# A change to a kernel

A Trainium2 kernel in raw Bass. Each change is traced through the code before it is run; then its result is given, and at the end why.

## The inputs

From the reference program:

~~~python
D_MODEL = 1024
BATCH = 1
SEQ = 256
DEPTH = 1
CHUNK = 64
D_POOL = D_MODEL // 2
POOL_WINDOWS = (2, 4, 8, 16)
POOL_GROUPS = len(POOL_WINDOWS)
POOL_GROUP_DIM = D_POOL // POOL_GROUPS
D_CONV = D_MODEL // 2
CONV_WIDTH = 3
D_IN = D_POOL + 3 * D_CONV + 2 * D_MODEL
N_KEYS = 128
N_EXPERTS = N_KEYS * N_KEYS
PEER_HEADS = 8
PEER_QUERY_DIM = 256
PEER_HALF = PEER_QUERY_DIM // 2
PEER_TOPK = 16
PEER_TOKEN_BLOCK = 128
RMS_EPS = 1e-6
DEPTH_2 = 2
N_A_LAYERS = DEPTH_2 // 2
N_B_LAYERS = DEPTH_2 - N_A_LAYERS
MEM_LEN = 256
MEM_HEADS = 4
MEM_HEAD_DIM = 64
MEM_W = MEM_HEADS * MEM_HEAD_DIM
MIX_W = D_MODEL
MAIN_W = MIX_W - MEM_W
GLA_HEADS = 4
GLA_DV = MAIN_W // GLA_HEADS
GLA_DK = GLA_DV // 2
GLA_RANK = 16
GLA_GATE_NORM = 16.0
GLA_CHUNK = 16
NSA_HEADS = 12
NSA_GROUPS = 4
NSA_HEAD_DIM = MAIN_W // NSA_HEADS
NSA_REP = NSA_HEADS // NSA_GROUPS
CMP_BLOCK = 32
CMP_STRIDE = 16
CMP_HIDDEN = 128
SEL_BLOCK = 64
SEL_TOPK = 16
WINDOW = 512
Q_BLOCK = 64
REL_BUCKETS = 32
def setup_inputs(seed=0):
    out = dict(first_inputs(seed))
    for name, value in second_inputs(seed + 1).items():
        if name != "x":
            out[name + "_2"] = value
    return out
def setup_inputs(seed=0):
    import zlib
    import numpy as np
    out = dict(_drawn_inputs(seed))
    spreads = {}
    factors = {'pool_scale': 3.101,
     'norm_mix_2': 5.157,
     'norm_mem_2': 8.0,
     'norm_ffn_2': 4.96,
     'conv_b_2': 8.0,
     'gla_b_gate_2': 8.0,
     'gla_out_norm_2': 8.0,
     'kv_norm_2': 8.0,
     'cmp_pos_2': 20.031,
     'cmp_b1_2': 200.0,
     'cmp_b2_2': 200.0,
     'final_norm_2': 22.917,
     'rel_bias_2': 3.903}
    for name, (base, spread) in spreads.items():
        noise = np.random.default_rng([zlib.crc32(name.encode()), seed]).standard_normal(out[name].shape)
        drawn = base * np.exp(spread * noise) if base else spread * noise
        out[name] = jnp.asarray(drawn.astype(out[name].dtype))
    for name, factor in factors.items():
        out[name] = (out[name] * factor).astype(out[name].dtype)
    return out
~~~

## The kernel

This version passes the check below. Parts that the changes do not touch are left out, as marked.

~~~python
import concourse.bass as bass
from concourse import mybir
from contextlib import ExitStack
S = 256
D = 1024
KT = D // 128
TT = S // 128
HEADS, TOPK, NKEYS = 8, 16, 128
UNITS = TT * HEADS
NBUF = 8
DEEP = 4
PAIRS = TOPK // 2
RING = 4
SLOT = 24 * 128
FT = 2816 // 128
PLAIN = 3
SEVEN = FT - PLAIN
GH, DK, DV = 4, 96, 192
LEVELS = 9
NC = (S - 32) // 16 + 1
# ... lines 21 to 28 stand in the diff
for _name, _c, _w in STREAM:
    SLOT0[_name] = _n
    _n += _c
GROUPS = [("mean_x", 1, DVE_), ("wina", 4, ACT_), ("mean_mem", 1, DVE_), ("bias", 2, ACT_), ("poolmap", 2, ACT_), ("mix", 8, DVE_),
          ("wout", 4, DVE_), ("mean_ffn", 1, DVE_), ("wqa", 1, DVE_), ("scores_a", 1, ACT_), ("woutb", 3, DVE_),
          ("wqb", 1, ACT_), ("scores_b", 1, ACT_), ("woutc", 1, DVE_), ("wqc", 1, ACT_), ("mean_ffn1", 1, DVE_), ("scores_c", 1, ACT_),
          ("wq3", 1, ACT_), ("scores_3", 1, ACT_), ("wq4", 1, ACT_), ("wqb1", 1, ACT_), ("scores_4", 1, ACT_),
          ("wq5", 1, ACT_), ("wqc1", 1, ACT_), ("scores_5", 1, ACT_), ("wq6", 1, ACT_), ("wqa1", 1, ACT_), ("scores_6", 1, ACT_),
# ... lines 37 to 46 stand in the diff
          ("wout1", 4, DVE_), ("mean_f1", 1, DVE_), ("ffn1", PLAIN, DVE_), ("mean_out", 1, DVE_)]
GROUP0, TAKER, TAKEN = {}, [], []
for _name, _c, _e in GROUPS:
    GROUP0[_name] = len(TAKER)
# ... lines 51 to 88 left out
CST = {}
_n = 0
for _name, _w in [("g_mix", 8), ("ident", 128), ("mean_d", 128), ("mean_dv", 128), ("iota", 16), ("seen", 2), ("flips", 6 * NC), ("own", 6)]:
    CST[_name] = _n
    _n += _w
CST_W = _n
class Steps:
    def __init__(self, eng, sem):
        self.eng, self.sem, self.n, self.at = eng, sem, 0, None
# ... lines 98 to 100 left out
    def join(self):
        self.eng.wait_ge(self.sem, self.n if self.at is None else self.at + (self.n - self.n0))
    def body(self, i, first, each):
        self.n0, self.each = self.n, each
        self.at = (i - first) * each + self.n
# ... lines 106 to 108 left out
        self.at = None
def program(nc, a, out):
# ... lines 111 to 114 left out
    with ctx:
        def sb(name, shape, dt=f32):
            return ctx.enter_context(nc.sbuf_tensor(name, shape, dt))
        def sem(name):
            return ctx.enter_context(nc.semaphore(name))
        wring = sb("wring", [128, RING, SLOT])
        xT = sb("xT", [128, KT, S])
        hT = sb("hT", [128, KT, S])
        cst = sb("cst", [128, CST_W])
# ... lines 124 to 127 left out
        eps = sb("eps", [128, 1])
        rstd = sb("rstd", [128, S])
# ... lines 130 to 133 left out
        def phase(at=0):
            free["at"] = at
        def take(*shape, rows=128):
            n = 1
            for d in shape:
                n *= d
            o = free["at"]
            free["at"] += n
            assert free["at"] <= AW, free["at"]
            v = arena[0:rows, o:o + n]
            if len(shape) == 2:
                v = v.rearrange("p (a b) -> p a b", b=shape[1])
            if len(shape) == 3:
                v = v.rearrange("p (a b c) -> p a b c", b=shape[1], c=shape[2])
            if len(shape) == 4:
                v = v.rearrange("p (a b c d) -> p a b c d", b=shape[1], c=shape[2], d=shape[3])
            return v
        def C(name, w, rows=128):
            return cst[0:rows, CST[name]:CST[name] + w]
        def P(name, i=0, w=1, rows=128):
            return prm[0:rows, PRM[name] + i:PRM[name] + i + w]
# ... lines 155 to 206 left out
        peer_o = arena[:, 0:TT * D].rearrange("p (a b) -> p a b", b=D)
        xgm = arena[:, 2048:4096].rearrange("p (k t) -> p k t", t=S)
        sq_both, sq_fin = memn
        phase()
# ... lines 211 to 217 stand in the diff
        reset = take(2, GH * S, rows=DK)
        xg = take(GH, S, rows=DK)
        ge = take(GH, S, rows=DK)
        cs = [take(GH, S, rows=DK) for _ in range(2)]
        dec = [take(GH, S, rows=DK) for _ in range(3)]
        qe = [take(GH, S, rows=DK) for _ in range(2)]
# ... lines 224 to 237 stand in the diff
        xgF = take(KT, S)
        phase()
# ... lines 240 to 256 left out
        kvc = take(4, S)
# ... lines 258 to 289 left out
        bank = [ctx.enter_context(nc.psum_tensor(f"bank{b}", [128, 512], f32)) for b in range(4)]
        wide = ctx.enter_context(nc.psum_tensor("wide", [128, 4, 512], f32))
# ... lines 292 to 298 left out
        w_full = [sem(f"w_full{r}") for r in range(RING)]
        d_full = [sem(f"d_full{r}") for r in range(RING)]
        group_full = sem("group_full")
        freed = {ACT_: sem("freed_by_act"), DVE_: sem("freed_by_dve")}
# ... lines 303 to 305 left out
        rooted = sem("rooted")
# ... lines 307 to 315 left out
        g_full = [sem(f"g_full{b}") for b in range(NBUF)]
        dots, gelu, wts, diags, v_used = sem("dots"), sem("gelu"), sem("wts"), sem("diags"), sem("v_used")
# ... lines 318 to 323 stand in the diff
        a_s, a_m, a_e, a_p, a_t, a_c, a_o, a_done = [sem(n) for n in (
            "att_scores", "att_max", "att_exp", "att_probs", "att_turned", "att_probsT", "att_sum", "att_out")]
# ... lines 326 to 349 left out
        def _(sp):
            sp.dma_start(cst[:, 0:8], a["cst"][:, 0:8]).then_inc(g_mix_in, 16)
# ... lines 352 to 355 left out
            for name, slots, width in STREAM:
                n0 = SLOT0[name]
                def load(slot, s, more=0):
# ... lines 359 to 365 left out
                    sp.dma_start(wring[:, (n0 + s) % RING, 0:width], a[name][slot]).then_inc(w_full[(n0 + s) % RING], 16)
                if name in ("ffn0", "ffn1"):
                    layer = int(name == "ffn1")
                    def load_up(s):
# ... lines 370 to 372 left out
                        sp.dma_start(wring[:, r, 0:2048], a[name][s][:, 0:2048]).then_inc(w_full[r], 16)
                    def load_down(s):
                        if s >= RING:
                            sp.wait_ge(f_down, layer * (FT - 1) + s - RING + 1)
                        elif layer:
                            sp.wait_ge(f_sum, 4)
                        else:
                            sp.wait_ge(group_full, USED[n0 + s - RING][1])
                        r = (n0 + s) % RING
                        sp.dma_start(wring[:, r, 2048:SLOT], a[name][s][:, 2048:SLOT]).then_inc(d_full[r], 16)
# ... lines 383 to 391 left out
                if name == "win":
                    for s in range(RING):
                        if s:
                            load(s, s)
                        if s == 0:
                            sp.dma_start(cst[:, 8:], a["cst"][:, 8:]).then_inc(loaded, 16)
# ... lines 398 to 401 left out
                    for r in range(2):
                        sp.dma_start(wring[:, r, 2048:SLOT], a["keys"][:, r]).then_inc(ends_in, 16)
                    for r in range(2):
                        sp.dma_start(wring[:, 2 + r, 2048:SLOT], a["wqa"][:, r]).then_inc(ends_in, 16)
# ... lines 406 to 415 left out
            for n in range(4):
                sp.wait_ge(normed, 8 * 10 + 2 * n + 2)
                sp.dma_start(out[:, 2 * n:2 * n + 2, :], hT[:, 2 * n:2 * n + 2, :]).then_inc(stored, 16)
            sp.wait_ge(stored, 64)
        @block.gpsimd
        def _(pool):
# ... lines 422 to 440 left out
            def weight_sums(layer, n):
# ... lines 442 to 446 left out
                pool.wait_ge(w_full[r % RING], 16 * (r // RING + 1))
# ... lines 448 to 456 left out
            def hidden_sums(layer, norms):
                b11, b12, b21, b22 = [hT[:, 4 * kh:4 * kh + 4, 128 * t:128 * t + 128] for kh in range(2) for t in range(2)]
                t1, t2, t3, t4 = [hsum[:, q] for q in range(4)]
                pool.wait_ge(normed, norms)
# ... lines 461 to 472 left out
            rows = a["rows"].tensor
# ... lines 474 to 561 left out
        def _(act):
            steps = Steps(act, sact)
            def copy(o, i, scale=1.0, func=ACT.Copy, bias=None):
                kw = {"bias": bias} if bias is not None else {}
                return nc.scalar.activation(o, i, func, scale=scale, **kw)
            def full(stage, i=0):
                act.wait_ge(group_full, GROUP0[stage] + i + 1)
                return bank[(GROUP0[stage] + i) % 4]
            def halves(b, rows=128):
                return b[0:rows, :].rearrange("p (a t) -> p a t", a=2)
# ... lines 572 to 575 left out
            def root(stage, i=0, rows=128, n=S):
                b = full(stage, i)[0:rows, 0:n]
                copy(b, b, func=ACT.Sqrt, bias=eps[0:rows]).then_inc(rooted, 1)
# ... lines 579 to 626 left out
            def queries(h, b):
                copy(qTa[:, 2 * h:2 * h + 2, :], halves(b)).then_inc(freed[ACT_], 1)
# ... lines 629 to 638 left out
            def memory(i):
                dst = memv[:, i // 2] if i % 2 else memk[:, i // 2]
                copy(dst, halves(full("memkv", i))).then_inc(freed[ACT_], 1)
            def both(t, k):
                return copy(sq_both[:, k, 128 * t:128 * t + 128], xT[:, k, 128 * t:128 * t + 128], func=ACT.Square,
                            scale=fin[:, 1, k:k + 1])
# ... lines 645 to 673 left out
            def keep_head(stage, h):
                copy(scores.rearrange("p (t h) n -> p t h n", t=TT)[:, :, h, :], halves(full(stage))).then_inc(freed[ACT_], 1)
# ... lines 676 to 684 left out
            for u in range(UNITS):
                k = u % DEEP
                for p in range(PAIRS):
                    n = u * PAIRS + p
                    if n == UNITS * PAIRS - 1:
                        for e in range(2):
# ... lines 691 to 694 left out
                            copy(diag[:, n % 4, e, :], ident, scale=wv[:, k, 2 * p + e:2 * p + e + 1]).then_inc(diags, 1)
# ... lines 696 to 704 left out
                    if u == HEADS and p == 0:
                        act.wait_ge(v_used, HEADS * TOPK)
                        copy(peer_o[:, 0, 0:512], wide[:, 2, :]).then_inc(peer_out, 1)
# ... lines 708 to 711 left out
            copy(peer_o[:, 1, 0:512], wide[:, 2, :]).then_inc(low_out, 1)
# ... lines 713 to 717 left out
            def expo(J):
# ... lines 719 to 721 left out
                for j in range(2):
                    src = wide[:, J % 2, j * S:(j + 1) * S]
# ... lines 724 to 728 left out
            def turned(J):
# ... lines 730 to 732 left out
                copy(Pt[:, J % 2], wide[:, 2, :].rearrange("p (a b) -> p a b", b=128)).then_inc(a_c, 1)
            def summed(J):
# ... lines 735 to 737 left out
                lo = 64 * (h % 2)
                copy(mo[lo:lo + 64, h // 2, :], wide[lo:lo + 64, 3, 0:S]).then_inc(a_done, 1)
            def decay(n):
# ... lines 741 to 743 left out
                copy(dec[n % 3], dec[n % 3], func=ACT.Exp, scale=-1.0 / 16).then_inc(g_exp, 1)
            def keep_v(i):
# ... lines 746 to 752 stand in the diff
            copy(glr, b[0:16, 0:S]).then_inc(freed[ACT_], 1)
            b = full("gla_qk0")
            act.wait_ge(scaled0, 2)
            copy(gq[:, 0:2, :], halves(b, DK), scale=float(DK) ** -0.5).then_inc(freed[ACT_], 1)
            for h in range(GH):
# ... lines 758 to 763 left out
            root("mean_fin")
            steps.join()
            act.wait_ge(freed[ACT_], TAKEN[GROUP0["gla_gate"] + 1])
            steps(copy(ge, xg, func=ACT.Abs))
            steps.join()
# ... lines 769 to 781 stand in the diff
            expo(1)
            keep_v(1)
# ... lines 784 to 797 left out
            summed(3)
            keep_v(3)
# ... lines 800 to 812 stand in the diff
                def lin(j, k):
                    act.wait_ge(group_full, j + (g0 + 1))
# ... lines 815 to 830 left out
                def silu(j, k):
                    act.wait_ge(f_conv, j + (k0 + 1))
                    copy(fsa[:, k % 2, :], fy[:, k % 2, 0, :], func=ACT.Silu).then_inc(f_silu, 1)
                def keep_product(j):
# ... lines 835 to 838 left out
                    copy(p1s, bank[(g0 + 3) % 4][:, 0:128]).then_inc(kept, 1)
# ... lines 840 to 875 left out
            for i in range(2):
                act.wait_ge(scaled, 4 + i + 1)
                copy(kvc[:, 2 * i:2 * i + 2, :], halves(full("kvc", i))).then_inc(freed[ACT_], 1)
            copy(nmq, halves(full("nsamq")), scale=0.125).then_inc(freed[ACT_], 1)
            copy(ngl, full("nsagl")[:, 0:72].rearrange("p (t g) -> p t g", t=TT), func=ACT.Sigmoid).then_inc(freed[ACT_], 1)
# ... lines 881 to 889 left out
            def queries1(i):
                copy(nq[:, 2 * i:2 * i + 2, :], halves(full(f"nsaq{i}")), scale=0.125).then_inc(freed[ACT_], 1)
            def keep_kv(i):
                copy(ksw[:, i] if i < 2 else vsw[:, i - 2], halves(full(f"kvs{i}"))).then_inc(freed[ACT_], 1)
# ... lines 894 to 900 left out
            def nsa_turned(J):
# ... lines 902 to 905 left out
                copy(nP[:, J % 2, 0:blocks, :], wide[:, 2, 0:blocks * 128].rearrange("p (a b) -> p a b", b=128)).then_inc(n_c, 1)
            def nsa_summed(J):
                m, base, tt = NSA[J]
                lo = 64 * base
# ... lines 910 to 950 left out
        def _(dve):
            steps = Steps(dve, sdve)
            V = nc.vector
            def full(stage, i=0):
                dve.wait_ge(group_full, GROUP0[stage] + i + 1)
                return bank[(GROUP0[stage] + i) % 4]
            def halves(b, rows=128):
                return b[0:rows, :].rearrange("p (a t) -> p a t", a=2)
            def norm(stage, src, outs):
# ... lines 960 to 978 left out
            def scale(stage, i=0):
# ... lines 980 to 1005 left out
            src = zp[0]
            for g in range(4):
# ... lines 1008 to 1013 left out
                src = dst
# ... lines 1015 to 1124 left out
            def join():
                steps.join()
                dve.sem_inc(fence["dve"])
            def select(u, step):
                k = u % DEEP
                t, h = divmod(u, HEADS)
                src = [scores[:, u, p * NKEYS:(p + 1) * NKEYS] for p in range(2)]
# ... lines 1132 to 1189 left out
            def weigh(u):
                k = u % DEEP
                for r in range(TOPK):
# ... lines 1193 to 1195 left out
                    V.tensor_tensor_reduce(out=G[:, n % NBUF, 0:D], in0=G[:, n % NBUF, 0:D],
                                           in1=wide[:, 0:2, :].rearrange("p a b -> p (a b)"),
                                           scale=1.0, scalar=0.0, op0=ALU.mult, op1=ALU.add,
# ... lines 1199 to 1231 left out
            def keep_sum(t):
                dve.wait_ge(v_used, HEADS * TOPK * (t + 1))
                V.tensor_copy(peer_o[:, t, 512:1024], wide[:, 3, :]).then_inc(peer_out, 1)
            def add_back(n, b):
# ... lines 1236 to 1239 left out
                if n < 2:
                    dve.drain().then_inc(freed[DVE_], 1)
# ... lines 1242 to 1261 left out
            for n in range(2, 4):
                dve.wait_ge(turned_back, n - 1)
                add_back(n, wide[:, n - 2, :])
                gain0(n)
            inverse("mean_mix0")
            b = full("gla_lr")
# ... lines 1268 to 1273 stand in the diff
            dve.wait_ge(late, 32)
            steps(V.scalar_tensor_tensor(out=xg, in0=xg, scalar=0.0, in1=ge, op0=ALU.min, op1=ALU.subtract))
            steps.join()
# ... lines 1277 to 1287 stand in the diff
            def keep_pairs(level):
                for t in range(TT if level < LEVELS - 1 else 1):
                    bv = full(f"gla_p{level}", t)[:].rearrange("p (h q) -> p h q", h=GH)
                    if level == 0:
                        ins = V.tensor_tensor(pairs[:, t], bv, ident.unsqueeze(1).broadcast_to([128, GH, 128]), ALU.mult)
                    elif level == LEVELS - 1:
                        ins = V.tensor_copy(pairs[:, 2], bv)
                    else:
                        dve.wait_ge(freed[DVE_], TAKEN[GROUP0[f"gla_p{level - 1}"] + t])
                        ins = V.copy_predicated(pairs[:, t], lvmask[:, level - 1, :].bitcast(u32).unsqueeze(1).broadcast_to(
                            [128, GH, 128]), bv)
                    ins.then_inc(freed[DVE_], 1)
            def maxi(J):
# ... lines 1301 to 1303 left out
                src = wide[:, J % 2, :].rearrange("p (a s) -> p a s", a=2)
# ... lines 1305 to 1307 left out
                V.tensor_reduce(m[:, J % 2, :], src, X, ALU.max, negate=True).then_inc(a_m, 1)
# ... lines 1309 to 1339 left out
            for n in range(6, LEVELS - 1):
                decayed(n)
# ... lines 1342 to 1365 stand in the diff
            finish(hT, xT, P("norm_ffn", 0, 8))
            scale("ffn0", 1)
            def ffn(stage, layer):
                g0, k0 = GROUP0[stage], layer * FT
                d0 = TAKEN[g0] - 1
                wcol = PRM["ffn_w"] + layer * 132
                def tap(j, k, tap_, c):
# ... lines 1373 to 1379 left out
                    src = bank[(g0 + k) % 4][:, c * S:c * S + S - sh] if plain else fu[:, k % 2, c, 0:S - sh]
                    return V.scalar_tensor_tensor(out=fy[:, k % 2, c, sh:S], in0=src, scalar=w_,
                                                  in1=fy[:, k % 2, c, sh:S], op0=ALU.mult, op1=ALU.add)
                def hidden(j, k):
                    dve.wait_ge(f_silu, j + (k0 + 1))
                    if not isinstance(j, int) or j >= 2:
                        dve.wait_ge(f_down, j + (layer * (FT - 1) - 1))
# ... lines 1387 to 1391 left out
                def tile(j):
                    far_taps(j, j)
                    steps.join()
                    tap(j, j, 1, 0).then_inc(f_conv, 1)
                    tap(j, j, 1, 1).then_inc(freed[DVE_], 1)
                    dve.wait_ge(freed[DVE_], j + (d0 + 1))
                    hidden(j, j)
                def seven(j, k, before=None):
                    n, m0 = j - PLAIN, layer * SEVEN
                    b1, b2, b3, b4 = [bank[(g0 + q) % 4] for q in (3, 0, 1, 2)]
                    def join(o, product_, own, i, after=0):
                        dve.wait_ge(prod, n * 7 + (7 * m0 + product_))
                        if after:
                            dve.wait_ge(joined, n * 7 + (7 * m0 + after))
                        V.tensor_tensor(o, own, i, ALU.add).then_inc(joined, 1)
# ... lines 1407 to 1436 left out
                tap(FT - 1, FT - 1, 1, 0).then_inc(f_conv, 1)
# ... lines 1438 to 1456 left out
            dve.wait_ge(freed[ACT_], TAKEN[GROUP0["nsagl"]])
# ... lines 1458 to 1465 left out
            V.tensor_tensor(hb, b[:, 0:136].rearrange("p (k n) -> p k n", k=2)[:, :, 16], P("cmp_b1", 0, 2), ALU.add).then_inc(c_b, 1)
# ... lines 1467 to 1470 left out
            for base in range(2):
                lo = 64 * base
# ... lines 1473 to 1475 left out
            V.tensor_tensor(v90, b[0:6 * NC, 64:192].rearrange("p (g d) -> p g d", g=2),
                            P("cmp_b2v", 0, 64, rows=6 * NC).unsqueeze(1).broadcast_to([6 * NC, 2, 64]), ALU.add)\
                .then_inc(freed[DVE_], 1)
            dve.wait_ge(freed[DVE_], TAKEN[GROUP0["cmp_out"]])
# ... lines 1480 to 1489 left out
            V.tensor_tensor(cE, sv, cm.unsqueeze(2).broadcast_to([128, 24, NC]), ALU.add).then_inc(c_e, 1)
            dve.drain().then_inc(freed[DVE_], 1)
# ... lines 1492 to 1501 left out
            V.tensor_tensor(cE, cE, cr.unsqueeze(2).broadcast_to([128, 24, NC]), ALU.mult).then_inc(c_p, 1)
# ... lines 1503 to 1545 left out
        def _(pe):
            MM = nc.tensor.matmul
            def begin(stage, i=0):
                g = GROUP0[stage] + i
                if g >= 4:
                    pe.wait_ge(freed[TAKER[g - 4]], TAKEN[g - 4])
                return bank[g % 4]
            def slot(name, i):
                n = SLOT0[name] + i
                pe.wait_ge(w_full[n % RING], 16 * (n // RING + 1))
                return wring[:, n % RING, :]
# ... lines 1557 to 1581 left out
            def project(w, src, b, rows=128, tiles=2, kt=KT, width=None, norms=None):
                width = width or rows
                for m in range(tiles):
                    for k in range(kt):
                        if norms is not None and m == 0:
                            pe.wait_ge(normed, norms + k + 1)
                        ins = MM(b[0:rows, m * S:(m + 1) * S], w[:, (m * kt + k) * width:(m * kt + k) * width + rows],
                                 src[:, k, :], start=k == 0, stop=k == kt - 1)
                return ins
            def done(ins, stage=None):
                ins.then_inc(group_full, 1)
# ... lines 1593 to 1600 left out
            def win_seven(n):
# ... lines 1602 to 1624 left out
                else:
                    pe.wait_ge(freed[DVE_], TAKEN[GROUP0["mean_mem"]])
# ... lines 1627 to 1663 left out
            def tokens(w, src, b, t, ms=(0, 1), norms=None):
                for m in ms:
                    for k in range(KT):
                        if norms and m == 0:
                            pe.wait_ge(normed, norms + k + 1)
# ... lines 1669 to 1704 left out
            def between(u, p):
# ... lines 1706 to 1748 left out
                elif u == UNITS - 1 and p == 0:
                    pe.wait_ge(gained0, 8)
# ... lines 1751 to 1757 stand in the diff
                    ins = nc.tensor.transpose(b[:, k * 128:(k + 1) * 128],
                                              peer_o[:, t, (4 * k4 + k) * 128:(4 * k4 + k + 1) * 128], ident)
# ... lines 1760 to 1766 left out
            def lead(stage, b, w, rows, m, t):
                for k in range(KT):
                    if t and stage == "gla_lr":
                        pe.wait_ge(gained0, 8 + k + 1)
                    ins = MM(b[0:rows, m * S + 128 * t:m * S + 128 * t + 128],
                             w[:, (m * KT + k) * rows:(m * KT + k + 1) * rows], xgm[:, k, 128 * t:128 * t + 128],
                             start=k == 0, stop=k == KT - 1)
                return ins
# ... lines 1775 to 1786 left out
            pe.wait_ge(freed[DVE_], TAKEN[GROUP0["wqa"]])
# ... lines 1788 to 1831 left out
            back(2, wide[:, 0, :]).then_inc(turned_back, 1)
            pe.wait_ge(peer_out, 3)
            back(3, wide[:, 1, :]).then_inc(turned_back, 1)
# ... lines 1835 to 1844 stand in the diff
                b = begin(f"gla_v{i}")
                for k in range(KT):
                    ins = MM(b[:, 0:384], hT[:, k, t * 128:(t + 1) * 128], w[:, k * 384:(k + 1) * 384],
# ... lines 1848 to 1854 stand in the diff
                    pe.wait_ge(g_qk, level)
                kk, qq = (gk, gq) if level == 0 else (ke[(level - 1) % 2], qe[(level - 1) % 2])
# ... lines 1857 to 1863 left out
            def give():
                pe.wait_ge(a_done, JOBS0.stop)
                pe.wait_ge(freed[ACT_], TAKEN[GROUP0["gla_v3"]])
# ... lines 1867 to 1886 stand in the diff
                layer, kind, h, tt = JOBS[J]
                _, _, _, _, _, _, mq = job_bufs(layer)
                if J - 2 >= (0 if layer == 0 else JOBS1.start):
                    pe.wait_ge(a_m, J - 1)
                    pe.wait_ge(a_e, J - 1)
                for j in range(2):
                    lo = 64 * (h % 2)
# ... lines 1894 to 1920 left out
            for h in range(GH):
                if h % 2 == 0:
                    b = begin("gla_gate", h // 2)
                ins = MM(b[0:DK, (h % 2) * S:(h % 2 + 1) * S], P("w_gate_up", DK * h, DK, rows=16), glr, start=True, stop=True)
                if h % 2:
                    done(ins)
            b = begin("mean_fin")
            pe.wait_ge(fin_done, 8)
# ... lines 1929 to 1939 stand in the diff
            score(0)
            score(1)
            pair(2)
            gla_v(1)
# ... lines 1944 to 1961 left out
            gla_g(0)
            give()
# ... lines 1964 to 1982 stand in the diff
                    MM(wide[:, n, :], zero[:, 0:128], zero[:], start=True, stop=False)
                def up(j, mean=None):
                    b = begin(stage, j)
                    w = slot(stage, j)
                    done(raw(w, xgF, b, gains, mean) if j < 2 else project(w, hT, b))
                def up_seven(j, k):
# ... lines 1989 to 2000 left out
                    if isinstance(j, int):
                        pe.wait_ge(w_full[r % RING], 16 * (r // RING + 1))
                    else:
                        pe.wait_ge(w_full[r % RING], up_seven.i * 16 + 16 * (r // RING + 1))
# ... lines 2005 to 2010 left out
                    if not later:
                        pe.wait_ge(h_sums, 4 * layer + 4)
                        pe.wait_ge(freed[DVE_], TAKEN[g0 + 2])
# ... lines 2014 to 2029 left out
                def down(j, k, last=False):
                    pe.wait_ge(f_hid, j + (k0 + 1))
                    pe.wait_ge(d_full[(n0 + k) % RING], down_loads(k) if isinstance(j, int) else up_seven.i * 16 + down_loads(k))
# ... lines 2033 to 2042 left out
                pe.wait_ge(normed, norms)
# ... lines 2044 to 2068 left out
            pe.wait_ge(freed[ACT_], TAKEN[GROUP0["nsamq"]])
# ... lines 2070 to 2093 left out
            def nsa_score(J):
                m, base, tt = NSA[J]
                lo, w = 64 * base, 128 * (tt + 1)
# ... lines 2097 to 2135 left out
            def wout1(n, half):
# ... lines 2137 to 2142 left out
                src = naT[:, k, :] if k < 6 else moT1[:, k - 6, :]
# ... lines 2144 to 2173 left out
            pe.wait_ge(freed[DVE_], TAKEN[GROUP0["cmp_out"]])
# ... lines 2175 to 2213 left out
def pack(w, width=128):
    kt, nt = w.shape[0] // 128, w.shape[1] // width
    t = w.reshape(kt, 128, nt, width).transpose(2, 1, 0, 3).reshape(nt // 2, 2, 128, kt * width)
    return t.transpose(0, 2, 1, 3).reshape(nt // 2, 128, 2 * kt * width)
def moving(w):
    return w.reshape(w.shape[0] // 128, 128, -1).transpose(1, 0, 2).reshape(1, 128, -1)
def layout(i):
    import numpy as np
    f = np.float32
    cat = np.concatenate
    col = lambda v: v.reshape(-1, 128).T
    L = {}
# ... lines 2226 to 2231 left out
    wq = pack(i["w_q"][0])
    L["wqa"], L["wq"] = wq[0].reshape(128, 2, 1024), wq[[1, 2, 5, 6, 7]]
    L["wq3"], L["wq4"] = wq[3].reshape(128, 2, 1024), wq[4].reshape(128, 2, 1024)
    L["keys"] = i["sub_keys"][0].transpose(3, 0, 1, 2).reshape(128, 2, 1024)
# ... lines 2236 to 2251 stand in the diff
        L[f"ffn{l}"] = cat([ab, down.reshape(FT, 128, D)], 2)
    kv = i["w_kv_shared_2"].reshape(D, 6, 256)
    L["kvc"] = cat([pack(kv[:, n]) for n in (0, 1)])
    L["kvs"] = cat([pack(kv[:, n]) for n in (2, 4)] + [moving(kv[:, n]) for n in (3, 5)])
# ... lines 2256 to 2267 left out
    def put(name, v):
        p[0:v.shape[0], PRM[name]:PRM[name] + v.shape[1]] = v
# ... lines 2270 to 2274 left out
    put("kv_norm", col(i["kv_norm_2"]))
    put("final_norm", col(i["final_norm_2"]))
    put("pool_scale", col(i["pool_scale"][0]))
    put("conv_w", i["conv_w"][0].reshape(3, 4, 128).transpose(2, 1, 0).reshape(128, 12))
# ... lines 2279 to 2285 stand in the diff
    put("group_w", i["pool_group_w"][0].transpose(1, 0, 2).reshape(128, 512))
    put("cmp_w2k", np.tile(i["cmp_w2_2"][0], (1, 2)))
    put("cmp_w2v", i["cmp_w2_2"][1])
    put("w_gate_up", i["gla_w_gate_up_2"][0])
# ... lines 2290 to 2305 left out
    L["invcnt"] = np.tile(np.stack([1.0 / np.minimum(t + 1, w) for w in (2, 4, 8, 16)]).astype(f)[None], (128, 1, 1))
    L["reset"] = np.tile(np.stack([np.arange(GH * S) % n != 0 for n in (16, S)]).astype(f)[None], (DK, 1, 1))
# ... lines 2308 to 2319 left out
def kernel(**inputs):
# ... lines 2321 to 2327 left out
    a["rows"] = nc.dram_tensor("rows_dram", (12, 896), f32, kind="Internal").ap()
# ... lines 2329 to 2334 left out
~~~

## The check

Each version is built for the chip and then run in the instruction-level simulator with its race detector on. The run must end, and the outputs must be finite and agree with the reference within bounds. A version can fail by a data race, a semaphore race, a deadlock, NaN or inf, wrong values, a read of memory that it has not written, or a refusal by the build. The simulator fills memory that was never written with NaN and refuses most reads of bytes that still belong to an earlier tile.

## Change 1, to the kernel above

~~~diff
--- before.py
+++ after.py
@@ -21,8 +21,8 @@
 EPS = 1e-6
 ACT_, DVE_ = "act", "dve"
 STREAM = [("win", 16, 2048), ("mix", 4, 2048), ("wout", 4, 2048), ("wq", 5, 2048),
-          ("memkv", 4, 2048), ("glalr", 1, 128), ("glaqk", 4, 1536), ("glamq", 1, 2048), ("glav", 2, 3072), ("glag", 4, 1536),
-          ("wout0", 4, 2560), ("ffn0", FT, 3072), ("kvc", 2, 2048), ("nsamq", 1, 2048), ("nsagl", 1, 288), ("nsaq", 3, 2048), ("kvs", 4, 2048),
+          ("memkv", 4, 2048), ("glalr", 1, 128), ("glaqk", 3, 2048), ("glamq", 1, 2048), ("glav", 2, 3072), ("glag", 3, 2048),
+          ("wout0", 4, 2048), ("ffn0", FT, 3072), ("kvc", 2, 2048), ("nsamq", 1, 2048), ("nsagl", 1, 288), ("nsaq", 3, 2048), ("kvs", 4, 2048),
           ("wout1", 4, 2048), ("ffn1", FT, 3072)]
 SLOT0 = {}
 _n = 0
@@ -37,10 +37,10 @@
           ("wq7", 1, ACT_), ("scores_ab1", 1, ACT_), ("scores_7", 1, ACT_), ("scores_c1", 1, ACT_),
           ("memkv", 4, ACT_),
           ("peer_back", 2, DVE_), ("gla_lr", 1, ACT_), ("mean_mix0", 1, DVE_), ("gla_qk0", 1, ACT_),
-          ("gla_gate", 2, ACT_), ("mean_fin", 1, DVE_), ("gla_qk1", 3, ACT_), ("gla_p0", 2, DVE_), ("gla_v0", 1, ACT_), ("gla_mq", 1, ACT_), ("gla_p1", 2, DVE_),
+          ("gla_gate", 2, ACT_), ("mean_fin", 1, DVE_), ("gla_qk1", 2, DVE_), ("gla_v0", 1, ACT_), ("gla_p0", 2, DVE_), ("gla_mq", 1, ACT_), ("gla_p1", 2, DVE_),
           ("gla_p2", 2, DVE_), ("gla_v1", 1, ACT_), ("gla_p3", 2, DVE_), ("gla_p4", 2, DVE_), ("gla_v2", 1, ACT_), ("gla_p5", 2, DVE_),
           ("gla_p6", 2, DVE_), ("gla_v3", 1, ACT_), ("gla_p7", 2, DVE_), ("gla_p8", 1, DVE_), ("gla_g0", 1, ACT_), ("gla_g1", 1, ACT_),
-          ("gla_ms", 2, DVE_), ("gla_g2", 1, ACT_), ("gla_g3", 1, ACT_), ("wout0", 4, DVE_),
+          ("gla_ms", 2, ACT_), ("gla_g2", 1, ACT_), ("wout0", 4, DVE_),
           ("mean_f0", 1, DVE_), ("ffn0", PLAIN, DVE_), ("mean_kv", 1, DVE_), ("kvc", 2, ACT_), ("nsamq", 1, ACT_), ("nsagl", 1, ACT_),
           ("cmp_hid", 1, ACT_), ("nsaq0", 1, ACT_), ("cmp_out", 1, DVE_), ("nsaq1", 1, ACT_), ("nsaq2", 1, ACT_),
           ("kvs0", 1, ACT_), ("cmp_s", 1, DVE_), ("kvs1", 1, ACT_), ("kvs2", 1, ACT_), ("cmp_pT", 1, ACT_), ("kvs3", 1, ACT_),
@@ -211,7 +211,8 @@
         sqC = take(KT, S)
         gq = take(GH, S, rows=DK)
         gk = take(GH, S, rows=DK)
-        gg = take(2 * GH, S, rows=DK)
+        gg = take(6, S)
+        moT = take(2, S)
         gmq = take(2, S)
         glr = take(S, rows=16)
         gv = take(TT, GH * DV)
@@ -224,14 +225,13 @@
         ke = [take(GH, S, rows=DK) for _ in range(2)]
         lvmask = take(LEVELS - 2, 128)
         pairs = take(3, GH, 128)
-        rinv = take(GH, S, rows=DK)
-        moT = take(2, S)
+        rinv = take(GH, S)
+        gout = take(6, S)
         attE = take(2, 2, S)
         attP = take(2, 4, 128)
         attm = take(2, 2)
         atts = take(2, 2)
         attr = take(2, 2)
-        gout = sqC[0:DK]
         phase(AW - KT * S)
         sqF = take(KT, S)
         phase(KT * S)
@@ -318,6 +318,7 @@
         peer_out = sem("peer_out")
         v_low, low_out, turned_back = sem("v_low_half"), sem("low_half_out"), sem("turned_back")
         gained0, scaled0, sq_done, fin_done = sem("gained_mix0"), sem("scaled_mix0"), sem("squares_both"), sem("squares_fin")
+        qk_kept = sem("qk_whole_heads_kept")
         onehot_in, bias_dram = sem("onehot_in"), sem("bias_dram")
         g_l, g_cs, g_dif, g_exp, g_qk, g_done, g_sq, g_out = [sem(n) for n in (
             "gate_logs", "gate_sums", "gla_to_middle", "gla_decay", "gla_decayed", "gla_summed", "gla_squared", "gla_out")]
@@ -746,7 +747,7 @@
                 c, t = divmod(i, 2)
                 copy(gv[:, t, 384 * c:384 * c + 384], full(f"gla_v{i}")[:, 0:384]).then_inc(freed[ACT_], 1)
             def keep_g(i):
-                copy(gg[:, 2 * i:2 * i + 2, :], halves(full(f"gla_g{i}"), DK), func=ACT.Silu).then_inc(freed[ACT_], 1)
+                copy(gg[:, 2 * i:2 * i + 2, :], halves(full(f"gla_g{i}")), func=ACT.Silu).then_inc(freed[ACT_], 1)
             b = full("gla_lr")
             act.wait_ge(scaled0, 1)
             act.wait_ge(fin_done, 8)
@@ -769,13 +770,14 @@
             steps(copy(ge, ge, func=ACT.Exp, scale=-1.0))
             steps.join()
             copy(ge, ge, func=ACT.Ln, bias=1.0).then_inc(g_l, 1)
-            copy(gq[:, 2:4, :], halves(full("gla_qk1", 0), DK), scale=float(DK) ** -0.5).then_inc(freed[ACT_], 1)
-            copy(gk[:, 0:2, :], halves(full("gla_qk1", 1), DK)).then_inc(freed[ACT_], 1)
+            b = full("gla_qk1", 0)
+            copy(gq[:, 2, :], b[0:DK, 0:S], scale=float(DK) ** -0.5)
+            copy(gk[:, 0, :], b[0:DK, S:2 * S]).then_inc(qk_kept, 1)
+            copy(gk[:, 1:3, :], halves(full("gla_qk1", 1), DK)).then_inc(qk_kept, 1)
             decay(0)
+            keep_v(0)
             decay(1)
-            copy(gk[:, 2:4, :], halves(full("gla_qk1", 2), DK)).then_inc(freed[ACT_], 1)
             decay(2)
-            keep_v(0)
             copy(gmq, halves(full("gla_mq")), scale=0.125).then_inc(freed[ACT_], 1)
             decay(3)
             expo(0)
@@ -800,13 +802,12 @@
             keep_g(0)
             act.wait_ge(g_done, 1)
             for n in range(2):
-                copy(sqC[0:DK, 4 * n:4 * n + 4, :], wide[0:DK, 2 * n:2 * n + 2, :].rearrange("p a (b t) -> p (a b) t", b=2),
+                copy(sqC[:, 4 * n:4 * n + 4, :], wide[:, 2 * n:2 * n + 2, :].rearrange("p a (b t) -> p (a b) t", b=2),
                      func=ACT.Square).then_inc(g_sq, 1)
             keep_g(1)
             for i in range(2):
-                root("gla_ms", i, DK, 2 * S)
+                copy(rinv[:, 2 * i:2 * i + 2, :], halves(full("gla_ms", i)), func=ACT.Sqrt, bias=eps[:]).then_inc(freed[ACT_], 1)
             keep_g(2)
-            keep_g(3)
             def ffn(stage, layer):
                 steps.join()
                 g0, k0 = GROUP0[stage], layer * FT
@@ -1268,6 +1269,9 @@
             V.tensor_tensor(b[0:16, 0:S], b[0:16, 0:S], rstd[0:16, :], ALU.mult).then_inc(scaled0, 1)
             finish(hT, xT, fin[:, 2, :])
             b = full("gla_qk0")
+            for m in range(2):
+                V.scalar_tensor_tensor(out=gq[32 * m:32 * m + 32, 3, :], in0=b[DK:128, m * S:(m + 1) * S], scalar=float(DK) ** -0.5,
+                                       in1=rstd[DK:128, :], op0=ALU.mult, op1=ALU.mult)
             V.tensor_tensor(halves(b, DK), halves(b, DK), rstd[0:DK, :].unsqueeze(1).broadcast_to([DK, 2, S]), ALU.mult).then_inc(scaled0, 1)
             norm("mean_fin", xT, [(xT, "g_final", 0)])
             dve.wait_ge(g_l, 1)
@@ -1277,11 +1281,19 @@
             for n in range(2):
                 V.tensor_tensor_scan(cs[n].rearrange("p h t -> p (h t)"), reset[:, n, :], xg.rearrange("p h t -> p (h t)"),
                                      0.0, ALU.mult, ALU.add).then_inc(g_cs, 1)
+            b = full("gla_qk1", 0)
+            dve.wait_ge(qk_kept, 1)
+            V.tensor_scalar(gq[64:DK, 3, :], b[DK:128, 0:S], float(DK) ** -0.5, None, ALU.mult)
+            V.tensor_copy(gk[0:32, 3, :], b[DK:128, S:2 * S]).then_inc(freed[DVE_], 1)
+            b = full("gla_qk1", 1)
+            dve.wait_ge(qk_kept, 2)
+            V.tensor_copy(gk[32:64, 3, :], b[DK:128, 0:S])
+            V.tensor_copy(gk[64:DK, 3, :], b[DK:128, S:2 * S]).then_inc(freed[DVE_], 1)
             def decayed(n):
                 if n >= 2:
                     dve.wait_ge(group_full, GROUP0[f"gla_p{n - 1}"] + 2)
                 elif n == 0:
-                    dve.wait_ge(freed[ACT_], TAKEN[GROUP0["gla_qk1"] + 2])
+                    dve.wait_ge(freed[DVE_], TAKEN[GROUP0["gla_qk1"] + 1])
                 dve.wait_ge(g_exp, n + 1)
                 V.tensor_tensor(qe[n % 2], gq, dec[n % 3], ALU.mult)
                 V.tensor_tensor(ke[n % 2], gk, dec[n % 3], ALU.mult).then_inc(g_qk, 1)
@@ -1342,24 +1354,20 @@
                 keep_pairs(n)
             keep_pairs(LEVELS - 1)
             for h in range(GH):
-                b = full("gla_ms", h // 2)
-                if h % 2 == 0:
-                    norm.n += 1
-                    dve.wait_ge(rooted, norm.n)
-                steps(V.reciprocal(rinv[:, h, :], b[0:DK, (h % 2) * S:(h % 2 + 1) * S]))
+                lo = 64 * (h % 2)
+                dve.wait_ge(freed[ACT_], TAKEN[GROUP0["gla_ms"] + h // 2])
+                steps(V.reciprocal(rinv[:, h, :], rinv[:, h, :]))
                 steps.join()
-                steps(V.tensor_tensor(gout[:, 2 * h:2 * h + 2, :], wide[0:DK, h, :].rearrange("p (b t) -> p b t", b=2),
-                                      rinv[:, h, :].unsqueeze(1).broadcast_to([DK, 2, S]), ALU.mult))
-                if h % 2:
-                    dve.drain().then_inc(freed[DVE_], 1)
-            steps.join()
-            for h in range(GH):
-                dve.wait_ge(freed[ACT_], TAKEN[GROUP0[f"gla_g{h}"]])
-                for v in range(2):
-                    j = 2 * h + v
-                    ins = V.scalar_tensor_tensor(out=gout[:, j, :], in0=gout[:, j, :], scalar=P("out_norm", v, rows=DK),
-                                                 in1=gg[:, j, :], op0=ALU.mult, op1=ALU.mult)
-                ins.then_inc(g_out, 1)
+                steps(V.tensor_tensor(gout[:, h, :], wide[:, h, 0:S], rinv[:, h, :], ALU.mult))
+                steps(V.tensor_tensor(gout[lo:lo + 64, 4 + h // 2, :], wide[lo:lo + 64, h, S:2 * S], rinv[lo:lo + 64, h, :], ALU.mult))
+                dve.wait_ge(freed[ACT_], TAKEN[GROUP0[f"gla_g{h // 2}"]])
+                steps.join()
+                V.scalar_tensor_tensor(out=gout[:, h, :], in0=gout[:, h, :], scalar=P("out_norm", 0), in1=gg[:, h, :],
+                                       op0=ALU.mult, op1=ALU.mult).then_inc(g_out, 1)
+            dve.wait_ge(freed[ACT_], TAKEN[GROUP0["gla_g2"]])
+            for j in range(4, 6):
+                V.scalar_tensor_tensor(out=gout[:, j, :], in0=gout[:, j, :], scalar=P("out_norm", 1), in1=gg[:, j, :],
+                                       op0=ALU.mult, op1=ALU.mult).then_inc(g_out, 1)
             add_groups("wout0", xgF, P("norm_ffn", 0, 8))
             inverse("mean_f0")
             scale("ffn0", 0)
@@ -1751,7 +1759,7 @@
                     lead("gla_lr", begin("gla_lr"), slot("glalr", 0), 16, 0, 0)
                 elif u == UNITS - 1 and p in (2, 4):
                     b = begin("gla_qk0") if p == 2 else bank[GROUP0["gla_qk0"] % 4]
-                    lead("gla_qk0", b, slot("glaqk", 0), DK, p // 2 - 1, 0)
+                    lead("gla_qk0", b, slot("glaqk", 0), 128, p // 2 - 1, 0)
             def back(n, b):
                 t, k4 = divmod(n, 2)
                 for k in range(4):
@@ -1835,10 +1843,10 @@
             done(lead("gla_lr", bank[GROUP0["gla_lr"] % 4], slot("glalr", 0), 16, 0, 1))
             done(mean_both(1, bank[GROUP0["mean_mix0"] % 4], 4))
             for m in range(2):
-                ins = lead("gla_qk0", bank[GROUP0["gla_qk0"] % 4], slot("glaqk", 0), DK, m, 1)
+                ins = lead("gla_qk0", bank[GROUP0["gla_qk0"] % 4], slot("glaqk", 0), 128, m, 1)
             done(ins)
             def gla_qk(stage, i, slot_):
-                done(project(slot("glaqk", slot_), hT, begin(stage, i), rows=DK, norms=None if i else 32))
+                done(project(slot("glaqk", slot_), hT, begin(stage, i), norms=None if i else 32))
             def gla_v(i):
                 c, t = divmod(i, 2)
                 w = slot("glav", c)
@@ -1848,7 +1856,7 @@
                              start=k == 0, stop=k == KT - 1)
                 done(ins)
             def gla_g(i):
-                done(project(slot("glag", i), hT, begin(f"gla_g{i}"), rows=DK))
+                done(project(slot("glag", i), hT, begin(f"gla_g{i}")))
             def pair(level):
                 last = level == LEVELS - 1
                 if level:
@@ -1867,20 +1875,22 @@
                 pe.wait_ge(freed[DVE_], TAKEN[GROUP0["gla_p8"]])
                 for h in range(GH):
                     for v in range(2):
-                        cols = slice(h * DV + v * DK, h * DV + (v + 1) * DK)
+                        c0 = 128 * h if v == 0 else 512 + 128 * (h // 2)
+                        cols = slice(c0, c0 + 128)
                         o = v * S
-                        MM(wide[0:DK, h, o:o + 128], gv[:, 0, cols], pairs[:, 0, h, :], start=True, stop=True)
-                        MM(wide[0:DK, h, o + 128:o + 256], gv[:, 1, cols], pairs[:, 1, h, :], start=True, stop=False)
-                        ins = MM(wide[0:DK, h, o + 128:o + 256], gv[:, 0, cols], pairs[:, 2, h, :], start=False, stop=True)
+                        MM(wide[:, h, o:o + 128], gv[:, 0, cols], pairs[:, 0, h, :], start=True, stop=True)
+                        MM(wide[:, h, o + 128:o + 256], gv[:, 1, cols], pairs[:, 1, h, :], start=True, stop=False)
+                        ins = MM(wide[:, h, o + 128:o + 256], gv[:, 0, cols], pairs[:, 2, h, :], start=False, stop=True)
                 ins.then_inc(g_done, 1)
             def mean_squares():
                 for h in range(GH):
                     pe.wait_ge(g_sq, h // 2 + 1)
                     if h % 2 == 0:
                         b = begin("gla_ms", h // 2)
-                    for v in range(2):
-                        ins = MM(b[0:DK, (h % 2) * S:(h % 2 + 1) * S], C("mean_dv", DK, rows=DK), sqC[0:DK, 2 * h + v, :],
-                                 start=v == 0, stop=v == 1)
+                    lo = 64 * (h % 2)
+                    MM(b[:, (h % 2) * S:(h % 2 + 1) * S], C("mean_dv", 128), sqC[:, 2 * h, :], start=True, stop=False)
+                    ins = MM(b[:, (h % 2) * S:(h % 2 + 1) * S], cst[lo:lo + 64, CST["mean_dv"]:CST["mean_dv"] + 128],
+                             sqC[lo:lo + 64, 2 * h + 1, :], start=False, stop=True)
                     if h % 2:
                         done(ins)
             def score(J):
@@ -1929,11 +1939,11 @@
             for k in range(2):
                 ins = MM(b[:, 0:S], C("mean_d", 128), sq_fin[:, k, :], start=k == 0, stop=k == 1)
             done(ins)
-            for i in range(3):
+            for i in range(2):
                 gla_qk("gla_qk1", i, i + 1)
-            pe.wait_ge(freed[ACT_], TAKEN[GROUP0["gla_qk1"] + 2])
+            gla_v(0)
+            pe.wait_ge(freed[DVE_], TAKEN[GROUP0["gla_qk1"] + 1])
             pair(0)
-            gla_v(0)
             done(project(slot("glamq", 0), hT, begin("gla_mq")))
             pair(1)
             pe.wait_ge(freed[ACT_], TAKEN[GROUP0["gla_mq"]])
@@ -1964,19 +1974,27 @@
             gla_g(1)
             mean_squares()
             gla_g(2)
-            gla_g(3)
+            def wout0(i, n):
+                k = (6, 7, 0, 1, 2, 3, 4, 5)[n]
+                if n == 0:
+                    begin("wout0", i)
+                    slot("wout0", i)
+                if k < 6:
+                    pe.wait_ge(g_out, k + 1)
+                b = bank[(GROUP0["wout0"] + i) % 4]
+                w = wring[:, (SLOT0["wout0"] + i) % RING, :]
+                src = gout[:, k, :] if k < 6 else moT[:, k - 6, :]
+                for m in range(2):
+                    o = (m * KT + k) * 128
+                    ins = MM(b[:, m * S:(m + 1) * S], w[:, o:o + 128], src, start=n == 0 and m == 0, stop=n == KT - 1 and m == 1)
+                if n == KT - 1:
+                    done(ins)
+            for n in range(4):
+                for i in range(4):
+                    wout0(i, n)
             for i in range(4):
-                b = begin("wout0", i)
-                w = slot("wout0", i)
-                for m in range(2):
-                    for n, k in enumerate((8, 9, 0, 1, 2, 3, 4, 5, 6, 7)):
-                        if i == 0 and m == 0 and k < 8 and k % 2 == 0:
-                            pe.wait_ge(g_out, k // 2 + 1)
-                        rows = DK if k < 8 else 128
-                        src = gout[:, k, :] if k < 8 else moT[:, k - 8, :]
-                        o = (m * 10 + k) * 128
-                        ins = MM(b[:, m * S:(m + 1) * S], w[0:rows, o:o + 128], src, start=n == 0, stop=n == 9)
-                done(ins)
+                for n in range(4, KT):
+                    wout0(i, n)
             def ffn(stage, layer, norms, gains, mean):
                 g0, n0, k0 = GROUP0[stage], SLOT0[stage], layer * FT
                 for n in range(4):
@@ -2236,16 +2254,17 @@
     mk = i["w_mem_kv_2"]
     L["memkv"] = cat([x for l in range(2) for x in (pack(mk[l][:, 0:256]), moving(mk[l][:, 256:512]))])
     gw = i["gla_w_in_2"][0]
-    L["glaqk"] = pack(gw[:, 0:768], DK)
-    L["glag"] = pack(gw[:, 1536:2304], DK)
+    own = np.arange(GH * DK).reshape(GH, DK)
+    keys = cat([x for h in range(3) for x in (own[h], own[3, 32 * h:32 * h + 32])])
+    vals = np.arange(GH * DV).reshape(GH, DV)
+    vals = cat([vals[:, 0:128].reshape(-1), vals[:, 128:DV].reshape(-1)])
+    L["glaqk"] = pack(cat([gw[:, keys], gw[:, GH * DK + keys]], 1))
+    L["glag"] = pack(gw[:, 1536 + vals])
     L["glamq"] = pack(gw[:, 2320:2576])
     L["glalr"] = moving(gw[:, 2304:2320])
-    L["glav"] = cat([moving(gw[:, 768:1152]), moving(gw[:, 1152:1536])])
+    L["glav"] = cat([moving(gw[:, 768 + vals[0:384]]), moving(gw[:, 768 + vals[384:768]])])
     wo = i["w_out_2"]
-    rows = np.zeros((10, 128, D), f)
-    rows[0:8, 0:DK] = wo[0][0:768].reshape(8, DK, D)
-    rows[8:10] = wo[0][768:].reshape(2, 128, D)
-    L["wout0"] = pack(rows.reshape(1280, D))
+    L["wout0"] = pack(cat([wo[0][vals], wo[0][768:]]))
     for l in range(2):
         up, down = i["w_up_2"][l], i["w_down_2"][l]
         ab = up.reshape(KT, 128, 2, FT, 128).transpose(3, 1, 2, 0, 4).reshape(FT, 128, 2048)
@@ -2279,7 +2298,8 @@
     put("ffn_w", i["conv_w_2"].reshape(2, 3, 2 * FT, 128).transpose(3, 0, 2, 1).reshape(128, -1))
     put("ffn_b", i["conv_b_2"].reshape(2 * 2 * FT, 128).T)
     put("b_gate", i["gla_b_gate_2"][0].reshape(GH, DK).T)
-    put("out_norm", i["gla_out_norm_2"][0].reshape(2, DK).T)
+    g = i["gla_out_norm_2"][0]
+    put("out_norm", np.stack([g[0:128], np.tile(g[128:DV], 2)], 1))
     put("cmp_b1", i["cmp_b1_2"].T)
     put("cmp_b2k", np.tile(i["cmp_b2_2"][0], 2)[:, None])
     put("cmp_b2v", np.tile(i["cmp_b2_2"][1][None], (6 * NC, 1)))
~~~

### Trace

1. The hunks, in order.
- STREAM: `glaqk` 3×2048, `glag` 3×2048, `wout0` width 2048; two ring slots fewer.
- GROUPS: `gla_qk1` 2 groups taken by DVE; `gla_v0` ahead of `gla_p0`; `gla_ms` taken by ACT; `gla_g3` gone.
- Arena: `gg` 6×S, `rinv` and `gout` on 128 rows, `moT` moved up.
- New semaphore `qk_kept`.
- ACT: `keep_g` on 128 rows; new `gq`/`gk` copies; `keep_v(0)` earlier; squares on 128 rows; Sqrt into `rinv` replaces `root("gla_ms")`.
- DVE: two `scalar_tensor_tensor` from `gla_qk0` rows 96:128; four moves from `gla_qk1`; `decayed(0)` wait; new output norm loop.
- PE: `lead`, `gla_qk`, `gla_g` on 128 rows; `give`, `mean_squares`; order `gla_v(0)`, `pair(0)`; interleaved `wout0`.
- Layout: permuted `keys`, `vals`, `wout0`, `out_norm`.

2. Layout of q and k. `keys` is three tiles of 128: head h (96) plus 32 columns of head 3. Slot 0 holds q0,q1; slot 1 holds q2,k0; slot 2 holds k1,k2. ACT copies slot 1 to `gq[:, 2]`, `gk[:, 0]` and slot 2 to `gk[:, 1:3]`. DVE writes `gq[0:32,3]`, `gq[32:64,3]`, `gq[64:96,3]` and the three parts of `gk[..,3]`. All four heads are covered. The `gla_qk0` tails take `rstd` and the scale, the `gla_qk1` tails come from normed `hT` and take the scale on q only. The mapping agrees.

3. Operand legality. The new `scalar_tensor_tensor` has `in0` in PSUM at partition 96 and one SBUF tensor input, `rstd[DK:128]`, with an immediate scalar. The Trainium skill, "VectorE: DVE Perf Modes", refuses only differing start partitions among SBUF inputs; there is one here. The `gout` ops use `lo:lo + 64` on all operands, or 0:128 on all. The 32-partition moves start at 0, 32, 64, 96. Whether the builder limits an output shifted to another quadrant, the Trainium skill does not say.

4. Is `gla_qk0` bank shared between ACT and DVE at once? DVE issues the two tail reads, then the in-place `tensor_tensor(...).then_inc(scaled0, 1)`. ACT waits `scaled0 >= 2`. The tail reads cover rows 96:128, a quadrant ACT and the in-place op do not touch. The next PE write waits on `freed[ACT_]`, which follows the later DVE instruction. Completion of the uncounted tail reads rests on DVE's FIFO queue; a detector objection is possible, and the same pattern stands in `decayed`, where `qe` carries no increment.

5. Do `gq` and `memn`/`xgm` alias? `gq[.., 3]` lies at arena offsets 2048+768 to 3072 if `phase()` at line 210 precedes `sqC = take(KT, S)` directly, as printed: `sqC` is 0:2048, `gq` 2048:3072, `gk` 3072:4096. `xgm` is `arena[:, 2048:4096]`. Readers of `xgm` are the `lead` matmuls of `gla_lr` and `gla_qk0`. DVE writes `gq[..,3]` after `full("gla_qk0")`, incremented by the last `lead` matmul; matmuls complete in program order. The write is ordered after those reads.

6. Arena shift. `gg` shrinks from 2048 to 1536 and `moT` adds 512, so `gmq`, `glr`, `gv` and later tiles keep their offsets up to `rinv`. The tail grows by 1536−512 = 1024 floats; AW is left out, so the total cannot be formed. `moT` now sits at 5632:6144, formerly part of `gg`, and is written at `summed`, earlier than `keep_g(3)` was. Earlier tenants of those bytes are in lines left out.

7. Deadlock on `gla_qk1`? Number groups from `gla_qk0` = a: gate a+1,a+2; `mean_fin` a+3; `gla_qk1` a+4,a+5; `gla_v0` a+6; `gla_p0` a+7,a+8; `gla_mq` a+9. `begin` of a+6 waits for ACT to free a+2, done before the Abs. ACT: `g_l`, two copies with `qk_kept` 1 and 2, `decay(0)`, `keep_v(0)`. DVE: scans, then waits `qk_kept` 1, 2, and frees a+4, a+5. PE runs `gla_v(0)`, waits for a+5, then `pair(0)`. `freed[DVE_]` order is `mean_fin`, qk1, qk1, p0; `freed[ACT_]` order is gate, v0, mq. Both follow GROUPS. `decay(0)` waits on differences whose issuer is left out; the issuer needs `g_cs`, which precedes the DVE waits. No cycle shows.

8. ACT writes to `gq`, `gk` before PE reads. `copy(gq[:, 2, :])` has no increment; the next ACT copy gives `qk_kept` 1. DVE waits on it, then frees; PE and `decayed(0)` wait on that. The chain holds through DVE. `gq[64:DK,3]` likewise precedes the incrementing copy.

9. `rooted` count. Two `root` calls go, and so do the two `norm.n += 1`. The counts stay matched.

10. `give` and `mean_squares`. For h=1, v=1: `c0` = 512, columns of `vals[:,128:192]` for heads 0 and 1; rows 64:128 belong to head 1, and `lo` = 64. For h=3: `c0` = 640, `lo` = 64. In `give`, each start clears bits of bank h, but the group at `o+128` is start then add, back to back. In `mean_squares`, h=0 finishes before h=1 starts in the same bank. The second matmul for odd h uses row tile 64:128 into the bank just written by a full-row matmul; the rows overlap the previous one's. `mean_dv` is 128 wide; whether rows 96:128 hold 1/192 is set in lines left out, and the diff does not alter it. The width 128 of the constant suggests a full fill but does not prove it.

11. Output loop. h=0: wait `gla_ms` 0, reciprocal, join, two products, wait `gla_g0`, join, gate with `gg[:,0]`; `g_out` 1. `gg` tiles 0,1 come from g0; 2,3 from g1; 4,5 from g2. The last join covers `gout[.., 4:6]` before j=4,5; `g_out` reaches 6. `freed[ACT_]` order: g0, g1, ms0, ms1, g2, as in GROUPS. `gla_ms` groups begin behind p7,p8-era banks, `wout0` i=0..3 wait on g1... with order g0,g1,ms0,ms1,g2,w0: w0 waits g1+… index: w0−4 = g1, w1 = ms0, w2 = ms1, w3 = g2, all ACT frees issued without `g_out`. No cycle.

12. `wout0` accumulation. Only n=0, m=0 has `start`. By the Trainium skill, "PSUM — Partial Sum Buffer", it clears the bits of the whole bank; m=1 finds clear bits on columns 256:512 and overwrites; later n accumulate. This is the stated idiom. `w` offset (m·8+k)·128 matches `pack` with kt=8; k=6,7 are the memory rows. `moT` is read after `give`'s `a_done` wait. All four slots are held at once; RING is 4, and their loads wait on glav1, glag0..2 users, all done before.

13. Ring shift. Two slots fewer move `ffn0`'s n0 by 2 mod 4. `w_full` counts are computed from n. `USED` and `down_loads` are left out. `load_down` waits `USED[n0+s-RING][1]`, the `wout0` groups, still completed in order i=0..3.

14. Weighing. No printed line gives a certain fault. Open points, all possible only: the fill of `mean_dv` rows 96:128, arena space and the moved `moT`, and uncounted same-engine instructions. The riskiest new access is DVE reading the `gla_qk1` banks that ACT also reads, closed by `dve.wait_ge(qk_kept, 1)` and `dve.wait_ge(qk_kept, 2)`. The forecast is a pass.

Verdict before the run: it passes the check (chance of passing: 62 in 100).

### Result

The version failed with a data race.

~~~text
PsumBankConflict: PSUM bank conflict (core 0): PE WRITE(bank3) and the earlier PE WRITE(bank3) both use PSUM bank 3, partitions 0-31, and nothing orders them: the earlier instruction is PE instruction #1744 and engine PE is only synchronized with PE instructions through #1726. PSUM collision: two Tensor Engine matmuls from different row tiles (stationary operands at SBUF partitions 0 and 64, tiling mode 64x128) write the same PSUM bank quadrant (partitions 0-127 and 0-127) without ordering. The PE array runs different row tiles of one tiling mode concurrently; on trn2 this is NRT error 1004 (PSUM_COLLISION) at 4 or more fp32 columns per matmul and silently wrong sums at 1-2 columns.
Prior Instruction I-10152 :  PE Matmult out=[dt.float32@bank3_set:[[512, 128], [1, 256]]] in=[dt.float32@arena_set+256:[[31900, 64], [1, 256]], dt.float32@cst_set+264:[[506, 64], [1, 128]]] start_tensor_calc=False stop_tensor_calc=True tile_size=(64, 128) tile_position=(0, 0) 
Current Instruction I-10155 :  PE Matmult out=[dt.float32@bank3_set+256:[[512, 128], [1, 256]]] in=[dt.float32@arena_set+2042368:[[31900, 64], [1, 256]], dt.float32@cst_set+32648:[[506, 64], [1, 128]]] start_tensor_calc=False stop_tensor_calc=True tile_size=(64, 128) tile_position=(64, 0)  update:S[group_full]++1
~~~

## Trying a fix

The message names two 64-row matmuls of `mean_squares` in bank3. The earlier one, I-10152, reads arena offset 256 and constants at partition 0: `sqC[.., 1, :]`, h=0. The current one, I-10155, reads 2042368 = 64 * 31900 + 3 * 256: `sqC[64:128, 3, :]`, h=1. Both heads share one `gla_ms` bank, and the added `lo = 64 * (h % 2)` puts them on row tiles 0 and 64. The full-row matmul between them gives no wait; PE is synchronized only through #1726, before #1744. Different columns do not help, since the collision counts by bank and quadrant. A repair needs a completion wait, an explicit drain or one row tile per bank. Pairing heads 0 and 2, then 1 and 3, needs no new semaphore; the reader of `rinv` must follow. No other printed line of the change mixes row tiles.

~~~diff
--- before.py
+++ after.py
@@ -1356,9 +1356,10 @@
             for h in range(GH):
                 lo = 64 * (h % 2)
-                dve.wait_ge(freed[ACT_], TAKEN[GROUP0["gla_ms"] + h // 2])
-                steps(V.reciprocal(rinv[:, h, :], rinv[:, h, :]))
+                r = 2 * (h % 2) + h // 2
+                dve.wait_ge(freed[ACT_], TAKEN[GROUP0["gla_ms"] + h % 2])
+                steps(V.reciprocal(rinv[:, r, :], rinv[:, r, :]))
                 steps.join()
-                steps(V.tensor_tensor(gout[:, h, :], wide[:, h, 0:S], rinv[:, h, :], ALU.mult))
-                steps(V.tensor_tensor(gout[lo:lo + 64, 4 + h // 2, :], wide[lo:lo + 64, h, S:2 * S], rinv[lo:lo + 64, h, :], ALU.mult))
+                steps(V.tensor_tensor(gout[:, h, :], wide[:, h, 0:S], rinv[:, r, :], ALU.mult))
+                steps(V.tensor_tensor(gout[lo:lo + 64, 4 + h // 2, :], wide[lo:lo + 64, h, S:2 * S], rinv[lo:lo + 64, r, :], ALU.mult))
                 dve.wait_ge(freed[ACT_], TAKEN[GROUP0[f"gla_g{h // 2}"]])
                 steps.join()
@@ -1884,13 +1885,13 @@
                 ins.then_inc(g_done, 1)
             def mean_squares():
-                for h in range(GH):
+                for h in (0, 2, 1, 3):
                     pe.wait_ge(g_sq, h // 2 + 1)
-                    if h % 2 == 0:
-                        b = begin("gla_ms", h // 2)
+                    if h < 2:
+                        b = begin("gla_ms", h)
                     lo = 64 * (h % 2)
-                    MM(b[:, (h % 2) * S:(h % 2 + 1) * S], C("mean_dv", 128), sqC[:, 2 * h, :], start=True, stop=False)
-                    ins = MM(b[:, (h % 2) * S:(h % 2 + 1) * S], cst[lo:lo + 64, CST["mean_dv"]:CST["mean_dv"] + 128],
+                    MM(b[:, (h // 2) * S:(h // 2 + 1) * S], C("mean_dv", 128), sqC[:, 2 * h, :], start=True, stop=False)
+                    ins = MM(b[:, (h // 2) * S:(h // 2 + 1) * S], cst[lo:lo + 64, CST["mean_dv"]:CST["mean_dv"] + 128],
                              sqC[lo:lo + 64, 2 * h + 1, :], start=False, stop=True)
-                    if h % 2:
+                    if h >= 2:
                         done(ins)
             def score(J):
~~~

Each `gla_ms` bank now receives 64-row matmuls from one row tile only, and still completes once, so `group_full` and `freed[ACT_]` keep their counts. ACT writes heads 0, 2, 1, 3 into `rinv`, and `r` reads them back in that order. Both squares are issued before ACT waits for `gla_ms`, so the earlier need for `g_sq` 2 makes no cycle. The remaining risk is a later fault in the moved ring slots, arena or interleaved `wout0`, which the stop hid. Chance of passing: 80 in 100.

The patched version passed the check.

The pass confirms that one row tile per `gla_ms` bank removes the reported conflict, and that `r` reads `rinv` in the new order with correct values; the patched version was not run on a chip. It cures the fault and adds no semaphore. It gives up an overlap: the first bank now holds heads 0 and 2, so the first `gla_ms` group also waits for `g_sq` 2. The printed code shows no other place to mend.

## Why change 1 failed

The deciding rule stands in the message and in the Trainium skill, "PSUM — Partial Sum Buffer": different row tiles may not write one bank at once, and software must order them. Before the change, `mean_squares` used `rows=DK` from partition 0 throughout, so every matmul there had the same row tile and queue order was enough.

By the skill, overlapping row-tile writes raise error 1004 on a chip at four or more columns; these write 256. Whether the intervening full-row matmul prevents the overlap on silicon: not run.

The trace in hindsight. Step 10 reached the place and closed it wrongly: "The second matmul for odd h uses row tile 64:128 into the bank just written by a full-row matmul; the rows overlap the previous one's." It compared that matmul only with its direct neighbour, not with head 0's matmul on rows 0:64, two matmuls earlier in the same bank.

"h=0 finishes before h=1 starts in the same bank" took issue order for exclusion. In-order start and end does not keep row tiles from overlapping. The printed `lo = 64 * (h % 2)` beside `begin("gla_ms", h // 2)`, with no wait on a PE completion, shows the pair.

Step 14 left the row tiles out of its open points, and its "No printed line gives a certain fault" is false: the printed `mean_squares` gives one. Its other open points, the `mean_dv` fill, the arena and the uncounted instructions, raised no fault in the run of the patched version.

To carry over. When a change splits a contraction into partial-row matmuls, list for each PSUM bank the tile position of every matmul that writes it, not only of adjacent ones. Two row tiles of one tiling mode in one bank and quadrant need separate banks or quadrants, or a wait on the first one's completion or an explicit drain between them.
